# A change to a kernel

A Trainium2 kernel in raw Bass. Each change is traced through the code before it is run; then its result is given, and at the end why.

## The inputs

From the reference program:

~~~python
D_MODEL = 1024
BATCH = 1
SEQ = 256
DEPTH = 2
N_A = DEPTH // 2
N_B = DEPTH - N_A
H_A = 16
NOPE_A = 64
ROPE_A = 32
V_A = 64
Q_LORA = 768
KV_LORA = 256
WIDTH_A = H_A * V_A
QBLOCK = 128
H_B = 16
HD_B = 64
WIDTH_B = H_B * HD_B
MOBA_BLOCK = 256
MOBA_TOPK = 3
QCHUNK = 8
THETA = 10000.0
LN_EPS = 1e-5
RMS_EPS = 1e-6
ALPHA = (2 * DEPTH) ** 0.25
BETA = (8 * DEPTH) ** (-0.25)
DEPTH_2 = 1
EPS = 1e-6
GRID_W = 64
D_MIX = D_MODEL
GLA_HEADS = 4
GLA_DK = 64
GLA_DV = 128
GLA_KEY_WIDTH = GLA_HEADS * GLA_DK
GLA_WIDTH = GLA_HEADS * GLA_DV
GLA_GATE_RANK = 16
GLA_GATE_NORM = 16.0
GLA_CHUNK = 64
ATT_HEADS = 8
ATT_KV_HEADS = 2
ATT_HEAD_DIM = 64
ATT_WIDTH = ATT_HEADS * ATT_HEAD_DIM
ATT_KV_WIDTH = ATT_KV_HEADS * ATT_HEAD_DIM
Q_BLOCK = 128
ROPE_THETA = 10000.0
N_GROUPS = 8
EXPERTS_PER_GROUP = 8
N_EXPERTS = N_GROUPS * EXPERTS_PER_GROUP
TOP_K = 2
D_EXPERT = 512
MOE_BLOCK = 128
D_IN = 2336
_drawn_inputs = setup_inputs
def setup_inputs(seed=0):
    out = dict(first_inputs(seed))
    for name, value in second_inputs(seed + 1).items():
        if name != "x":
            out[name + "_2"] = value
    return out
def setup_inputs(seed=0):
    import zlib
    import numpy as np
    out = dict(_drawn_inputs(seed))
    spreads = {}
    factors = {'mla_q_norm': 8.0,
     'mla_kv_norm': 8.0,
     'gla_up_fwd_bias_2': 3.324,
     'gla_up_bwd_bias_2': 2.951,
     'gla_out_gain_2': 6.815,
     'q_norm_gain_2': 3.028,
     'k_norm_gain_2': 4.171,
     'att_out_gain_2': 3.177,
     'norm2_gain_2': 2.891,
     'b_group_2': 6.954,
     'b_expert_2': 8.0,
     'final_gain_2': 2.834}
    for name, (base, spread) in spreads.items():
        noise = np.random.default_rng([zlib.crc32(name.encode()), seed]).standard_normal(out[name].shape)
        drawn = base * np.exp(spread * noise) if base else spread * noise
        out[name] = __import__('jax').numpy.asarray(drawn.astype(out[name].dtype))
    for name, factor in factors.items():
        out[name] = (out[name] * factor).astype(out[name].dtype)
    return out
~~~

## The kernel

This version passes the check below. Parts that the changes do not touch are left out, as marked.

~~~python
from contextlib import ExitStack
import numpy as np
import concourse.bass as bass
from concourse import mybir
ALU = mybir.AluOpType
ACT = mybir.ActivationFunctionType
AX = mybir.AxisListType
F32 = mybir.dt.float32
F32R = mybir.dt.float32r
BF16 = mybir.dt.bfloat16
I32 = mybir.dt.int32
P = 128
D = 1024
SEQ = 256
TILES = SEQ // P
KD = D // P
# ... lines 17 to 20 left out
HD = 64
# ... lines 22 to 25 left out
RMS_EPS = 1e-6
GH, GDK, GDV = 4, 64, 128
GW = GH * GDK
CHUNK = 64
NCHUNK = SEQ // CHUNK
QH, KVH = 8, 2
NG, EPG = 8, 8
NE = NG * EPG
FE = 512
SLOTS = 32
GROUP = 4
# ... lines 37 to 39 left out
RING = 6
FRONT = 4
FRONT_SLOT = (4, 0, 2, 3)
SLOT = 4096
LAG = 2
BLOCKS = (
# ... lines 46 to 70 left out
def block_of(job):
    name, b, _ = job
# ... lines 73 to 87 left out
GATE_TURNED_AT = {7: 0, 11: 1, 15: 2}
KV_ORDER = [(way, step) for step in range(SEQ // 64 - 1) for way in range(2)]
RSQRT = {}
_at = 0
# ... lines 92 to 98 stand in the diff
GAIN_N1, GAIN_MIX, GAIN_N2, GAIN_ROWS = 0, 8, 16, 24
def shape_constants():
    f = np.float32
    tok = np.arange(SEQ, dtype=f)
# ... lines 103 to 112 left out
    row, col = np.floor(tok / 64).astype(f), (tok % 64).astype(f)
# ... lines 114 to 118 left out
    src, dst = i[:, None], i[None, :]
# ... lines 120 to 138 left out
    at, out = 0, {}
# ... lines 140 to 143 left out
def build(nc, t):
    where, const_cols = const_layout()
    with ExitStack() as ctx:
        def sb(name, shape, dt=F32):
            return ctx.enter_context(nc.sbuf_tensor(name, shape, dt))
        def sem(name):
            return ctx.enter_context(nc.semaphore(name))
        bank = [ctx.enter_context(nc.psum_tensor(f"bank{i}", [P, 512], F32)) for i in range(8)]
# ... lines 152 to 164 left out
        ring = sb("ring", [P, RING, SLOT])
        ring_lo = shared("ring_lo", [P, RING, SLOT], ring_at)
        consts = sb("consts", [P, const_cols])
        res = sb("res", [P, TILES, D])
# ... lines 169 to 171 left out
        expert_area = nc.alloc_sbuf_tensor_at("expert_area", [P, KD * SEQ], F32, offset=xt_at)
        spare_at = aligned()
        spare = sb("spare", [P, 2, SLOT])
        def within_spare(name, shape, at, dt=F32):
# ... lines 176 to 187 left out
        wide = sb("wide", [P, TILES, D])
# ... lines 189 to 192 left out
        early_down = nc.alloc_sbuf_tensor_at("early_down", [P, SLOT], F32, offset=val_at)
# ... lines 194 to 206 left out
        small = sb("small", [P, 512])
# ... lines 208 to 211 left out
        rstd = sb("rstd", [P, RSQRT_COLS])
# ... lines 213 to 219 left out
        def const(name):
            a, n = where[name]
            return consts[:, a:a + n]
# ... lines 223 to 248 left out
        final_row = tmp[:, 1, :]
# ... lines 250 to 257 left out
        hidden_t = unused[:, 1024:1152]
# ... lines 259 to 261 left out
        top1, best1, top1_negative, top2, best2, ratio = (small[:, a:a + 2] for a in (168, 170, 172, 174, 176, 178))
        share, share1, share2 = (small[:, a:a + 2] for a in (180, 182, 184))
        logits = small[:, 0:2 * (NG + NE)].rearrange("p (t n) -> p t n", t=TILES)
        routing = tmp[:, 0, :].rearrange("p (t n) -> p t n", t=TILES)
        g_work, g_low = routing[:, :, 0:NG], routing[:, :, NG:2 * NG]
        work1, hot1, second, work2, chosen, part2 = (routing[:, :, a:a + NE] for a in (16, 80, 144, 208, 272, 336))
        q_scale = small[:, 192:194]
        logit_bank = bank[6:8]
        ranks_in = [bank[6][:, P:P + NE], bank[2][:, 0:NE]]
        counts_in = bank[3][:, 0:NE]
        routed = wide.rearrange("p t (c k) -> p t c k", c=KD)
        last_weighted = tmp[:, 0, 0:4 * P].rearrange("p (e t s) -> p e t s", e=2, t=TILES)
# ... lines 274 to 279 stand in the diff
        x_landed = [sem(f"x_landed{i}") for i in range(3)]
        warm_set = sem("warm_set")
        first_chunk_hi = sem("first_chunk_hi")
        first_chunk_split = sem("first_chunk_split")
# ... lines 284 to 291 left out
        row_landed = sem("row_landed")
# ... lines 293 to 354 left out
        first_gate_up_landed = [sem(f"first_gate_up_landed{i}") for i in range(GROUP)]
        first_down_landed = [sem(f"first_down_landed{i}") for i in range(GROUP)]
        first_part_used = sem("first_part_used")
        second_gate_up_landed = [sem(f"second_gate_up_landed{i}") for i in range(GROUP)]
        second_down_landed = [sem(f"second_down_landed{i}") for i in range(GROUP)]
# ... lines 360 to 368 left out
        hidden_ready = sem("hidden_ready")
        hidden_t_ready = sem("hidden_t_ready")
        down_in_psum = sem("down_in_psum")
# ... lines 372 to 383 stand in the diff
        res_kept = sem("res_kept")
        gates_ready = sem("gates_ready")
        act_chain = sem("act_chain")
        dve_chain = sem("dve_chain")
        out_ready = sem("out_ready")
        out_stored = sem("out_stored")
# ... lines 390 to 470 left out
        def _(sp):
            sp.dma_start(consts[:, 0:P], t["consts"][:, 0:P]).then_inc(ident_landed, 16)
            x_rows = t["x"].rearrange("b (t p) d -> p (b t) d", p=P)
            w_rows = t["mla_w_in"][0][:, 0:512].rearrange("(c p) n -> p c n", p=P)
            for i in range(4):
                if i < 3:
                    part = (slice(0, 256), slice(256, 512), slice(512, D))[i]
                    sp.dma_start(res[:, :, part], x_rows[:, :, part]).then_inc(x_landed[i], 16)
                sp.dma_start(quarter_of(i)[0].rearrange("p (c n) -> p c n", c=2),
                             w_rows[:, 2 * i:2 * i + 2, :]).then_inc(quarter_signal(i), 16)
            def load_small():
                for at, src in ((slice(0, Q_LORA), t["mla_q_norm"]), (slice(Q_LORA, D), t["mla_kv_norm"])):
                    sp.dma_start(latent_row[:, at], src.to_broadcast([P, src.shape[1]])).then_inc(latent_row_landed, 16)
                rows = ((GAIN_N1, t["norm1_gain_2"], 8),
# ... lines 485 to 490 left out
                for dst, src in ((router_b[:, 0:NG], t["b_group_2"]), (router_b[:, NG:], t["b_expert_2"]),
                                 (head_gain[:, 0:HD], t["q_norm_gain_2"]), (head_gain[:, HD:], t["k_norm_gain_2"])):
                    sp.dma_start(dst, src.to_broadcast([P, src.shape[1]])).then_inc(small_landed, 16)
                sp.dma_start(pick_gain[:], t["norm2_gain_2"][0].rearrange("(p c) -> p c", c=KD)).then_inc(
# ... lines 495 to 503 left out
            for b, (name, kc, first, n) in enumerate(BLOCKS):
# ... lines 505 to 510 left out
                dst = ring[:, slot_of(b), 0:kc * n].rearrange("p (c n) -> p c n", c=kc)
                sp.dma_start(dst, src).then_inc(block_landed[b % FRONT], 16)
                if b == 13:
                    load_router()
                if b == 2:
                    load_small()
                    sp.dma_start(consts[:, P:], t["consts"][:, P:]).then_inc(consts_landed, 16)
            def gate_or_up(name, e, dst, signal):
                src = t[name][0, bass.ds(e, 1)].rearrange("e (p c) f -> p (e c f)", c=KD)
                sp.dma_start(dst, src).then_inc(signal, 16)
            def down(e, dst, signal):
                src = t["w_down_2"][0, bass.ds(e, 1)].rearrange("e (p k) n -> p (e k n)", k=4)
                sp.dma_start(dst, src).then_inc(signal, 16)
# ... lines 524 to 533 left out
            def down_taken(count):
                return lambda: sp.wait_ge(down_in_psum, count)
            def load_further_experts(first, rounds, before=0):
                with sp.Fori(0, rounds) as r:
                    for i in range(GROUP):
                        taken = before + first + GROUP * r + (GROUP - 1 + i)
                        load_expert(GROUP * r + (first + GROUP + i), i % 2, hidden_taken(taken), down_taken(taken))
            def load_last_expert():
# ... lines 542 to 558 stand in the diff
                down(1, ring[:, 5, :], first_down_landed[1])
                projected("w_in_2", 4)
                gate_or_up("w_up_2", 0, ring[:, 1, :], first_gate_up_landed[0])
                down(0, ring[:, 2, :], first_down_landed[0])
                sp.wait_ge(decay_in_psum, 2)
                sp.wait_ge(gqa_ready, 2)
                gate_or_up("w_up_2", 3, spare[:, 1, :], first_gate_up_landed[3])
                sp.wait_ge(gla_intra, 2)
                down(2, early_down[:], first_down_landed[2])
                gate_or_up("w_up_2", 1, extra[:, 1, :], first_gate_up_landed[1])
# ... lines 569 to 588 left out
            for part in range(4):
# ... lines 590 to 594 left out
                for k, name in enumerate(("w_gate_2", "w_up_2")):
                    sp.dma_start(ring[:, k, at], t[name][0, 4].rearrange("(p c) f -> p (c f)", c=KD)[:, at]).then_inc(
# ... lines 597 to 617 left out
            for e in range(9, 3 * GROUP):
                load_expert(e, e % 2, hidden_taken(e - 1), down_taken(e - 1))
            load_further_experts(2 * GROUP, ROUNDS - 4)
            for i in range(GROUP - 1):
                e = NE - GROUP + i
                load_expert(e, i % 2, hidden_taken(e - 1), down_taken(e - 1))
            load_last_expert()
            sp.wait_ge(routing_ready, 1)
            most = sp.value_load(largest[0:1, 0:1], min_val=0, max_val=SEQ)
            with sp.If(most > SLOTS):
                with sp.Fori(1, PASSES) as p:
# ... lines 629 to 638 stand in the diff
            def scale_gla_heads(r, n):
                pool.wait_ge(rsqrt_done, n + 1)
                for tile in range(TILES):
                    o = wide[:, tile, 0:512]
# ... lines 643 to 656 left out
            def zero_other_heads():
                pool.wait_ge(proj_in_psum, JOB["moba_w_in", 0, 1] + 1)
                pairs = q_b.rearrange("p (c two) s -> p c two s", two=2)
                for odd in range(2):
                    rows = slice(HD * (1 - odd), HD * (2 - odd))
                    nc.gpsimd.memset(pairs[rows, :, odd, :], 0.0).then_inc(q_b_zeroed, 1)
# ... lines 663 to 673 left out
            for name, (n, a, w) in RSQRT.items():
# ... lines 675 to 679 left out
                nc.gpsimd.tensor_tensor(rstd[:, a:a + w], var[:, a:a + w], power[:, 0:w], ALU.pow).then_inc(
# ... lines 681 to 688 left out
        def _(act):
            def split_first(i):
                w, _, hi = quarter_of(i)
                act.wait_ge(quarter_signal(i), 16)
                if i == 0:
                    nc.scalar.copy(hi[:, 0:512], w[:, 0:512]).then_inc(first_chunk_hi, 1)
                    nc.scalar.copy(hi[:, 512:1024], w[:, 512:1024]).then_inc(hi_ready, 1)
                else:
                    nc.scalar.copy(hi, w).then_inc(hi_ready, 1)
            def split_second(i):
                w, _, hi = quarter_of(i, 1)
                act.wait_ge(second_quarter_signal(i), 16)
                nc.scalar.copy(hi, w).then_inc(hi_ready, 1)
            def turned_hi(i):
                act.wait_ge(tr_in_psum, i + 1)
                nc.scalar.copy(first_part(xt_hi, i), turned_part(i)).then_inc(x_hi_drained, 1)
# ... lines 705 to 712 left out
            def load_row(dst, src, signal):
                act.dma_start(dst, src.rearrange("(a n) -> a n", a=1).to_broadcast([P, src.shape[0]])).then_inc(
                    signal, 16)
# ... lines 716 to 721 left out
            def squares(src, column, spare=tmp[:, 0, :]):
                return nc.scalar.activation(spare[:, 0:src.shape[-1]], src, ACT.Square,
                                            accum_out=small[:, column:column + 1])
            chain = [0]
            def link(ins):
                chain[0] += 1
                ins.then_inc(act_chain, 1)
                act.wait_ge(act_chain, chain[0])
            def split_hi(b, piece, chunks=range(4)):
                k, w, _, hi = piece_of(b, piece)
# ... lines 732 to 930 left out
            def norm1(tile):
                n, a, _ = RSQRT[f"norm1t{tile}"]
                act.wait_ge(rsqrt_done, n + 1)
                return rstd[:, a:a + 1]
            def take_att(b, tile):
                r = norm1(tile)
                src = start_job(("w_in_2", b, tile))
                if b == 0:
                    nc.scalar.mul(z_in[:, tile, :], src[:, 0:32], r)
                    nc.scalar.mul(att_q[:, tile, 0:384], src[:, 32:416], r).then_inc(proj_in_sbuf, 1)
                else:
                    nc.scalar.mul(att_q[:, tile, 384:512], src[:, 0:128], r)
                    nc.scalar.mul(att_kv[:, tile, :], src[:, 128:384], r).then_inc(proj_in_sbuf, 1)
# ... lines 944 to 954 left out
            for tile in range(TILES):
# ... lines 956 to 959 left out
                nc.scalar.activation(log, log, ACT.Ln, bias=const("ones")[:, 0:1]).then_inc(decay_log, 1)
            for tile in range(TILES):
# ... lines 962 to 964 left out
                nc.scalar.mul(gla_qk[:, tile, GW:512], src[:, GW:512], norm1(tile)).then_inc(proj_in_sbuf, 1)
            for tile in range(TILES):
# ... lines 967 to 979 left out
                nc.scalar.mul(val[:, tile, 0:512], src[:], norm1(tile)).then_inc(proj_in_sbuf, 1)
# ... lines 981 to 987 left out
            for tile in range(TILES):
                act.wait_ge(gla_intra, tile + 1)
                o = wide[:, tile, 0:512].rearrange("p (a o e) -> p a o e", a=2, o=2)
                for odd in range(2):
                    src = gla_bank[tile][odd][:, 0:256].rearrange("p (a e) -> p a e", a=2)
                    nc.scalar.copy(o[:, :, odd, :], src).then_inc(gla_copied, 1)
            softmax_groups()
            act.wait_ge(gla_gated, 2)
            for tile in range(TILES):
                act.wait_ge(proj_in_sbuf, JOB["w_out_2", 1, tile] + 1)
                squares(res[:, tile, :], 186 + tile, unused).then_inc(sumsq_done, 1)
                n, a, _ = RSQRT[f"norm2t{tile}"]
                act.wait_ge(rsqrt_done, n + 1)
                nc.scalar.mul(routed[:, tile].rearrange("p c k -> p k c"),
                              res[:, tile, :].rearrange("p (k c) -> p k c", c=KD), rstd[:, a:a + 1]).then_inc(
# ... lines 1003 to 1009 left out
            def silu_gate(n, i):
                act.wait_ge(hidden_in_psum, GROUP * n + (i + 1))
                nc.scalar.activation(act_g, hidden_in[:, 0:P], ACT.Silu).then_inc(silu_done, 1)
            def drain_down(n, i):
                act.wait_ge(down_in_psum, GROUP * n + (i + 1))
                nc.scalar.copy(expert_out[SLOTS * i:SLOTS * i + SLOTS, 0:256], down_in[0:32, :])
                nc.scalar.copy(expert_out[SLOTS * i:SLOTS * i + SLOTS, 256:512],
                               down_in[32:64, :]).then_inc(down_drained_act, 1)
            def expert_rounds(rounds, base):
                with act.Fori(0, rounds) as r:
                    for i in range(GROUP):
                        silu_gate(base + r, i)
                        drain_down(base + r, i)
# ... lines 1023 to 1054 stand in the diff
            def link(ins):
                chain[0] += 1
                ins.then_inc(dve_chain, 1)
                dve.wait_ge(dve_chain, chain[0])
            def rsqrt(name):
                n, a, w = RSQRT[name]
                dve.wait_ge(rsqrt_done, n + 1)
                return rstd[:, a:a + w]
            def ask(name, ins):
                ins.then_inc(rsqrt_asked, 1)
            def variances(name):
                n, a, w = RSQRT[name]
                return var[:, a:a + w]
            tr = [0]
            def drain(dst, gain=None, rows=P, width=512):
# ... lines 1070 to 1075 left out
                else:
                    blocks = width // P
                    ins = nc.vector.tensor_tensor(dst, src, gain.rearrange("p (c a) -> p c a", a=1).to_broadcast(
# ... lines 1079 to 1148 left out
            for k in range(2):
                g = head_gain[:, HD * k:HD * k + HD]
                pairs = g.rearrange("p (d two) -> p d two", two=2)
                scale = HD ** -0.5 if k == 0 else 1.0
                for tile in range(TILES):
# ... lines 1154 to 1156 left out
                    for x in range(2):
                        dst = rope_g[:, 2 * k + 1, at].rearrange("p (d two) -> p d two", two=2)[:, :, x]
# ... lines 1159 to 1469 left out
                    link(rope_b(x, tile, heads, rope_g[:, k, at], rope_g[:, k + 1, at], "pairs", 0))
# ... lines 1471 to 1502 left out
            def mask_scores(tile):
# ... lines 1504 to 1506 left out
                for way in range(2):
                    mask = const("cum_fwd" if way == 0 else "cum_bwd")[:, P:2 * P].bitcast(I32)
                    for odd in range(2):
                        dst = (masked, masked_back)[way][:, tile, :].rearrange("p (a o s) -> p a o s", a=2, o=2)[:, :, odd, :]
# ... lines 1511 to 1565 left out
            def choose(tile):
# ... lines 1567 to 1570 left out
                nc.vector.scalar_tensor_tensor(logits[:, tile, :], logit_bank[tile][:, 0:NG + NE], r, router_b[:],
                                               ALU.mult, ALU.add).then_inc(logits_taken, 1)
# ... lines 1573 to 1592 left out
                nc.vector.scalar_tensor_tensor(chosen[:, tile, :], work2[:, tile, :], best2[:, at], hot1[:, tile, :],
                                               ALU.is_equal, ALU.add).then_inc(mask_ready, 1)
# ... lines 1595 to 1600 left out
            def onehot_of(r, tile):
                nc.vector.tensor_tensor(
                    onehot[:, tile, :].rearrange("p (e s) -> p e s", e=GROUP),
                    const("iota").rearrange("p (e s) -> p e s", e=1).to_broadcast([P, GROUP, SLOTS]),
                    rank[:, tile, bass.ds(GROUP * r, GROUP)].rearrange("p (e s) -> p e s", s=1).to_broadcast(
                        [P, GROUP, SLOTS]), ALU.is_equal).then_inc(onehot_ready, 1)
# ... lines 1607 to 1644 left out
            def hidden_of(x):
                dve.wait_ge(silu_done, x + 1)
                gate_up = [a.rearrange("p (q k) -> p k q", k=4) for a in (act_g, hidden_in[:, P:2 * P])]
                nc.vector.tensor_tensor(hidden.rearrange("p (k q) -> p k q", k=4), *gate_up, ALU.mult).then_inc(
                    hidden_ready, 1)
                dve.wait_ge(hidden_ready, x + 1)
                nc.vector.transpose(hidden_t, hidden).then_inc(hidden_t_ready, 1)
            def drain_down(n, i):
                dve.wait_ge(down_in_psum, GROUP * n + i + 1)
                nc.vector.tensor_copy(expert_out[SLOTS * i:SLOTS * i + SLOTS, 512:768], down_in[64:96, :])
                nc.vector.tensor_copy(expert_out[SLOTS * i:SLOTS * i + SLOTS, 768:1024],
                                      down_in[96:128, :]).then_inc(down_drained_dve, 1)
            def expert_round(r, n, following=True, taken=False):
# ... lines 1658 to 1660 left out
                if following:
                    dve.wait_ge(onehot_ready, 3 * n + 3)
                    onehots(r + 1)
                take_back(n)
# ... lines 1665 to 1670 stand in the diff
                for e in range(2):
                    slots = slice(P - SLOTS * (2 - e), P - SLOTS * (1 - e))
                    for tile in range(TILES):
                        last = nc.vector.tensor_copy(
                            last_weighted[:, e, tile, :].rearrange("p (j s) -> p j s", j=4),
                            weighted[:, tile, slots].rearrange("p (j s) -> p j s", j=1).to_broadcast([P, 4, SLOTS]))
# ... lines 1677 to 1679 left out
                for i in range(GROUP):
                    hidden_of(GROUP * n + i)
                    if i == 0:
                        dve.wait_ge(last_back_in_psum, 1)
# ... lines 1684 to 1692 stand in the diff
            nc.vector.tensor_copy(largest[:], small[:, 190:191]).then_inc(routing_ready, 1)
            dve.wait_ge(gates_exp, 2)
            link(nc.vector.scalar_tensor_tensor(share, ratio, 1.0, g_sum, ALU.add, ALU.mult))
            link(nc.vector.reciprocal(share1, share))
            link(nc.vector.tensor_tensor(share2, share1, ratio, ALU.mult))
# ... lines 1698 to 1701 left out
            link(last)
# ... lines 1703 to 1714 left out
            with dve.If(most > SLOTS):
                dve.wait_ge(final_in_psum, TILES)
                with dve.Fori(1, PASSES) as p:
                    dve.wait_ge(onehot_ready, 3 * ROUNDS * p)
                    nc.vector.tensor_scalar(rank[:], rank[:], -float(SLOTS), None, ALU.add).then_inc(rank_moved, 1)
                    dve.wait_ge(rank_moved, p)
                    onehots(0)
                    with dve.Fori(0, ROUNDS - 1) as r:
# ... lines 1723 to 1753 stand in the diff
            def transposes(blocks):
                n = tr[0]
                if n >= 2:
                    pe.wait_ge(tr_in_sbuf, n - 1)
                for i, x in enumerate(blocks):
                    rows, cols = x.shape[0], x.shape[-1]
                    last = nc.tensor.transpose(tr_bank[n % 2][0:cols, P * i:P * i + rows], x, ident[0:rows, 0:rows])
# ... lines 1761 to 1765 left out
            def project(job, between=()):
# ... lines 1767 to 1769 left out
                _, kc, _, width = BLOCKS[b]
# ... lines 1771 to 1782 left out
            def project_piece(job, piece, chunks=range(4)):
                n = JOB[job]
                tile, b = job[2], block_of(job)
                k, _, lo, hi = piece_of(b, piece)
                per = BLOCKS[b][1] // 2
                lo, hi = (a.rearrange("p (c n) -> p c n", c=per) for a in (lo, hi))
                dst = proj_bank[n % 2][:, 0:BLOCKS[b][3]]
# ... lines 1790 to 1804 left out
            def project_keys(part, tile):
                n = JOB["mla_w_ukv", part, tile]
                k, _, lo, hi = piece_of(block_of(("mla_w_ukv", 0, 0)), part // 2)
# ... lines 1808 to 1829 left out
            def attention_pairs(kind, scores, values, last_job, beside):
                def score(p):
                    h, tile = heads_of(p)
                    keys, dst = keys_of(tile), pair_bank(p)
# ... lines 1834 to 1838 left out
                    for j in range(2):
                        lhs, rhs = scores(h + j, tile, keys)
                        last = nc.tensor.matmul(dst[:, keys * j:keys * j + keys], lhs, rhs, start=(j == 0), stop=(j == 1),
                                                skip_group_check=True)
# ... lines 1843 to 1919 left out
            def first_quarter(i):
                _, lo, hi = (a.rearrange("p (c n) -> p c n", c=2) for a in quarter_of(i))
# ... lines 1922 to 2141 left out
            for tile in range(TILES):
                for h in range(GH):
                    pair, odd = h // 2, h % 2
                    rows = slice(GDK * odd, GDK * odd + GDK)
                    for j in range(2):
                        chunk = 2 * tile + j
                        ways = [(0, chunk - 1)] * (chunk > 0) + [(1, NCHUNK - 2 - chunk)] * (chunk < NCHUNK - 1)
                        for k, (way, step) in enumerate(ways):
                            nc.tensor.matmul(gla_bank[tile][odd][CHUNK * j:CHUNK * j + CHUNK, GDV * pair:GDV * pair + GDV],
# ... lines 2151 to 2153 left out
                                             skip_group_check=True)
            for tile in range(TILES):
                for h in range(GH):
                    pair, odd = h // 2, h % 2
                    last = nc.tensor.matmul(gla_bank[tile][odd][:, GDV * pair:GDV * pair + GDV], masked[:, tile, P * h:P * h + P],
                                            val[:, tile, GDV * h:GDV * h + GDV], start=False, stop=True,
                                            skip_group_check=True)
# ... lines 2161 to 2196 left out
            def pick_first(tile):
                pe.wait_ge(onehot_ready, tile + 1)
                pe.wait_ge(routed_ready, tile + 1)
                for c in range(KD):
                    last = nc.tensor.matmul(bank[c // 4][:, P * (c % 4):P * (c % 4) + P], routed[:, tile, c, :],
                                            onehot[:, tile, :], start=(tile == 0 and c % 4 == 0), stop=(tile == TILES - 1),
                                            skip_group_check=True)
# ... lines 2204 to 2212 left out
            nc.tensor.matmul(ranks_in[1], const("ones"), chosen[:, 0, :], start=True, stop=False, skip_group_check=True)
# ... lines 2214 to 2219 left out
            nc.tensor.matmul(ranks_in[1], const("tri"), chosen[:, 1, :], start=False, stop=True,
                             skip_group_check=True).then_inc(ranks_in_psum, 1)
            for tile in range(TILES):
                last = nc.tensor.matmul(counts_in, const("ones"), chosen[:, tile, :], start=(tile == 0),
                                        stop=(tile == 1))
# ... lines 2225 to 2252 left out
            def down(down_w, chunks):
                w = down_w if isinstance(down_w, list) else [down_w[:, D * k:D * k + D] for k in range(4)]
                for k in chunks:
                    for j in range(4):
                        last = nc.tensor.matmul(down_in[SLOTS * j:SLOTS * j + SLOTS, :],
                                                hidden_t[:, SLOTS * k:SLOTS * k + SLOTS],
                                                w[k][:, 256 * j:256 * j + 256], start=(k == 0), stop=(k == 3))
                if k == 3:
                    last.then_inc(down_in_psum, 1)
            def down_drained(x):
                pe.wait_ge(down_drained_act, x)
                pe.wait_ge(down_drained_dve, x)
# ... lines 2265 to 2276 left out
            def expert(n, i, fixed=None, unsignalled=0):
                x = GROUP * n + i
                gate_up, down_w = gate_up_of(fixed, i), down_of(fixed, i)
# ... lines 2280 to 2299 left out
                if i:
                    down_drained(x)
                down(down_w, range(4))
            def expert_round(n, fixed=None, unsignalled=0):
# ... lines 2304 to 2307 left out
                for i in range(GROUP):
                    expert(n, i, fixed, unsignalled)
                pe.wait_ge(back_ready, n + 1)
                down_drained(GROUP * n + GROUP)
                for k in range(4):
                    tile, half = k // 2, k % 2
# ... lines 2314 to 2319 stand in the diff
                pe.wait_ge(last_weighted_ready, 1)
                for e in range(2):
                    for tile in range(TILES):
# ... lines 2323 to 2328 stand in the diff
                rows = slice(0, SLOTS * 2)
                for tile in range(TILES):
                    for half in range(2):
                        at = slice(512 * half, 512 * half + 512)
# ... lines 2333 to 2364 stand in the diff
            most = pe.value_load(largest[0:1, 0:1], min_val=0, max_val=SEQ)
            with pe.Fori(2, ROUNDS - 1) as r:
# ... lines 2367 to 2372 stand in the diff
def kernel(**inputs):
    import concourse.bacc as bacc
    from concourse.bass_utils import run_bass_kernel_spmd as run
    nc = bacc.Bacc("TRN2", target_bir_lowering=False, num_devices=1,
                   dynamic_dma_scratch_size=1024)
    arrays = {name: np.ascontiguousarray(a) for name, a in inputs.items()}
    arrays["consts"] = np.concatenate(list(shape_constants().values()), axis=1)
# ... lines 2380 to 2384 left out
~~~

## The check

Each version is built for the chip and then run in the instruction-level simulator with its race detector on. The run must end, and the outputs must be finite and agree with the reference within bounds. A version can fail by a data race, a semaphore race, a deadlock, NaN or inf, wrong values, a read of memory that it has not written, or a refusal by the build. The simulator fills memory that was never written with NaN and refuses most reads of bytes that still belong to an earlier tile.

## Change 1, to the kernel above

~~~diff
--- before.py
+++ after.py
@@ -92,7 +92,7 @@
 for _n, (_name, _w) in enumerate((("mla", 4), ("ln0t0", 1), ("ln0t1", 1), ("ln1t0", 1), ("ln1t1", 1),
                                   ("norm1t0", 1), ("norm1t1", 1),
                                   ("qk", 20), ("gla", 8), ("att0", 1), ("att1", 1),
-                                  ("norm2t0", 1), ("norm2t1", 1), ("finalt0", 1), ("finalt1", 1))):
+                                  ("norm2t0", 1), ("norm2t1", 1), ("final", 2))):
     RSQRT[_name] = (_n, _at, _w)
     _at += _w
 RSQRT_COLS = _at
@@ -274,6 +274,12 @@
         last_back = tmp[:, 0, 4 * P:8 * P]
         last_out = [weighted.rearrange("p t s -> p (t s)"), onehot.rearrange("p t s -> p (t s)")]
         final_sum = [[bank[4], bank[5]], [bank[6], bank[7]]]
+        last_down_in = [bank[0][:, 0:P], bank[3][:, 2 * P:3 * P]]
+        gain_row = early_down[0:1, 0:D]
+        last_sum = early_down[:, D:D + 512]
+        square_out = [early_down[:, a:a + 512] for a in (D + 512, 2 * D, 2 * D + 512)]
+        square_dve = early_down[:, 3 * D:3 * D + 512]
+        idle_bank = bank[1]
         hidden_in = bank[2][:, 0:2 * P]
         back_in, down_in = bank[3][:, 0:2 * P], bank[3][:, 2 * P:4 * P]
         late_down = [tmp[:, 1, :], res[:, 0, :], tmp[:, 0, :], res[:, 1, :]]
@@ -372,12 +378,18 @@
         down_drained_act = sem("down_drained_act")
         down_drained_dve = sem("down_drained_dve")
         last_landed = [sem(f"last_landed{i}") for i in range(4)]
+        last_half_in_psum = sem("last_half_in_psum")
+        last_half_act = sem("last_half_act")
+        last_half_dve = sem("last_half_dve")
+        row_in_psum = sem("row_in_psum")
+        row_ready = sem("row_ready")
         last_weighted_ready = sem("last_weighted_ready")
         last_back_in_psum = sem("last_back_in_psum")
         last_back_ready = sem("last_back_ready")
         final_begun = sem("final_begun")
         final_in_psum = sem("final_in_psum")
         final_squared = sem("final_squared")
+        first_half_squared = sem("first_half_squared")
         row_multiplied = sem("row_multiplied")
         out_ready_act = sem("out_ready_act")
         sum_in_psum = sem("sum_in_psum")
@@ -542,17 +554,17 @@
                 e = NE - 1
                 gate_up = ring[:, 3:5, :].rearrange("p m (c f) -> p m c f", c=KD)
                 hidden_taken(e - 1)()
-                src = t["w_gate_2"][0, e].rearrange("(p c) f -> p c f", c=KD)
-                sp.dma_start(gate_up[:, 0], src).then_inc(last_landed[0], 16)
-                src = t["w_up_2"][0, e].rearrange("(p c) f -> p c f", c=KD)
                 for half in range(2):
                     at = slice(4 * half, 4 * half + 4)
-                    sp.dma_start(gate_up[:, 1, at], src[:, at]).then_inc(last_landed[half], 16)
+                    for k, name in enumerate(("w_gate_2", "w_up_2")):
+                        src = t[name][0, e].rearrange("(p c) f -> p c f", c=KD)
+                        sp.dma_start(gate_up[:, k, at], src[:, at]).then_inc(last_landed[half], 16)
                 down_taken(e - 1)()
-                src = t["w_down_2"][0, e].rearrange("(p k) n -> p (k n)", k=4)
+                src = t["w_down_2"][0, e].rearrange("(p k) n -> p k n", k=4)
+                dst = ring[:, 2, :].rearrange("p (k n) -> p k n", k=4)
                 for half in range(2):
-                    at = slice(2048 * half, 2048 * half + 2048)
-                    sp.dma_start(ring[:, 2, at], src[:, at]).then_inc(last_landed[2 + half], 16)
+                    at = slice(512 * half, 512 * half + 512)
+                    sp.dma_start(dst[:, :, at], src[:, :, at]).then_inc(last_landed[2 + half], 16)
             def load_first_experts():
                 projected("w_in_2", 3)
                 gate_or_up("w_gate_2", 0, ring[:, 0, :], first_gate_up_landed[0])
@@ -629,10 +641,9 @@
                     for e in range(GROUP):
                         load_expert(e, e % 2, hidden_taken(NE * p + (e - 1)), down_taken(NE * p + (e - 1)))
                     load_further_experts(0, ROUNDS - 1, NE * p)
-            for n, (tile, at) in enumerate(((0, 0), (0, 512), (1, 512))):
-                half = slice(at, at + 512)
-                sp.wait_ge(out_ready, n + 1)
-                sp.dma_start(t["out"][0, tile * P:(tile + 1) * P, half], wide[:, tile, half]).then_inc(out_stored, 16)
+            for tile in range(TILES):
+                sp.wait_ge(out_ready, tile + 1)
+                sp.dma_start(t["out"][0, tile * P:(tile + 1) * P, 512:D], wide[:, tile, 512:D]).then_inc(out_stored, 16)
             sp.wait_ge(out_stored, 16 * 4)
         @block.gpsimd
         def _(pool):
@@ -1023,32 +1034,41 @@
             expert_rounds(ROUNDS - 1, 0)
             act.wait_ge(routing_ready, 1)
             most = act.value_load(largest[0:1, 0:1], min_val=0, max_val=SEQ)
-            load_row(final_row, t["final_gain_2"], row_landed)
+            act.dma_start(gain_row, t["final_gain_2"].rearrange("(a n) -> a n", a=1)).then_inc(row_landed, 16)
             for i in range(GROUP):
                 silu_gate(ROUNDS - 1, i)
                 if i < 2:
                     drain_down(ROUNDS - 1, i)
-                else:
+                elif i == 2:
                     act.wait_ge(down_in_psum, NE - GROUP + i + 1)
-                    nc.scalar.copy(last_out[i - 2][0:64, :], down_in[0:64, :]).then_inc(down_drained_act, 1)
+                    nc.scalar.copy(last_out[0][0:64, :], down_in[0:64, :]).then_inc(down_drained_act, 1)
+            def final_squares(tile, half):
+                return nc.scalar.activation(square_out[2 * half + tile], final_sum[tile][half][:], ACT.Square,
+                                            accum_out=small[:, 144 + 2 * half + tile:145 + 2 * half + tile])
+            act.wait_ge(last_half_in_psum, 1)
+            nc.scalar.copy(last_out[1][0:64, 0:P], last_down_in[0][0:64, :]).then_inc(last_half_act, 1)
+            def first_half_squares(multiplied):
+                final_squares(0, 0).then_inc(first_half_squared, 1)
+                act.wait_ge(row_multiplied, multiplied + 1)
+                final_squares(1, 0).then_inc(first_half_squared, 1)
+            act.wait_ge(final_in_psum, 1)
+            first_half_squares(0)
+            act.wait_ge(down_in_psum, NE)
+            nc.scalar.copy(last_out[1][0:64, P:2 * P], last_down_in[1][0:64, :]).then_inc(down_drained_act, 1)
             with act.If(most > SLOTS):
                 with act.Fori(1, PASSES) as p:
                     expert_rounds(ROUNDS, ROUNDS * p)
                 act.wait_ge(sum_in_psum, ALL_SUMS)
-            for tile in range(TILES):
-                act.wait_ge(final_in_psum, tile + 1)
-                if tile:
-                    act.wait_ge(row_multiplied, 1)
-                for half in range(2):
-                    k = 2 * tile + half
-                    last = nc.scalar.activation(expert_area[:, 512 * k:512 * k + 512], final_sum[tile][half][:],
-                                                ACT.Square, accum_out=small[:, 144 + k:145 + k])
-                last.then_inc(final_squared, 1)
-            n, a, _ = RSQRT["finalt1"]
+                first_half_squares(2)
+            act.wait_ge(final_in_psum, 2)
+            final_squares(0, 1).then_inc(final_squared, 1)
+            n, a, _ = RSQRT["final"]
             act.wait_ge(rsqrt_done, n + 1)
-            nc.scalar.mul(wide[:, 1, 0:512], wide[:, 1, 0:512], rstd[:, a:a + 1]).then_inc(out_ready_act, 1)
-            act.wait_ge(out_ready_act, 1)
-            act.dma_start(t["out"][0, P:2 * P, 0:512], wide[:, 1, 0:512]).then_inc(out_stored, 16)
+            for tile in range(TILES):
+                nc.scalar.mul(wide[:, tile, 0:512], res[:, tile, 0:512], rstd[:, a + tile:a + tile + 1]).then_inc(
+                    out_ready_act, 1)
+                act.wait_ge(out_ready_act, tile + 1)
+                act.dma_start(t["out"][0, tile * P:(tile + 1) * P, 0:512], wide[:, tile, 0:512]).then_inc(out_stored, 16)
         @block.vector
         def _(dve):
             chain = [0]
@@ -1665,6 +1685,12 @@
                 for i in range(GROUP):
                     hidden_of(GROUP * n + i)
                     drain_down(n, i)
+            def first_half_multiplied(squared):
+                for tile in (1, 0):
+                    if tile == 0:
+                        dve.wait_ge(first_half_squared, squared + 1)
+                    nc.vector.tensor_tensor(res[:, tile, 0:512], final_sum[tile][0][:], final_row[:, 0:512],
+                                            ALU.mult).then_inc(row_multiplied, 1)
             def last_round(n):
                 weights(n, n)
                 dve.wait_ge(onehot_ready, 3 * n + 3)
@@ -1684,9 +1710,19 @@
                         nc.vector.tensor_copy(last_back, bank[0][:]).then_inc(last_back_ready, 1)
                     if i < 2:
                         drain_down(n, i)
-                    else:
+                        dve.wait_ge(row_in_psum, i + 1)
+                        nc.vector.tensor_copy(final_row[:, 512 * i:512 * i + 512], idle_bank[:]).then_inc(row_ready, 1)
+                    elif i == 2:
                         dve.wait_ge(down_in_psum, GROUP * n + i + 1)
-                        nc.vector.tensor_copy(last_out[i - 2][64:P, :], down_in[64:P, :]).then_inc(down_drained_dve, 1)
+                        nc.vector.tensor_copy(last_out[0][64:P, :], down_in[64:P, :]).then_inc(down_drained_dve, 1)
+                dve.wait_ge(last_half_in_psum, 1)
+                nc.vector.tensor_copy(last_out[1][64:P, 0:P], last_down_in[0][64:P, :]).then_inc(last_half_dve, 1)
+                dve.wait_ge(final_in_psum, 1)
+                dve.wait_ge(row_ready, 2)
+                first_half_multiplied(0)
+                dve.wait_ge(down_in_psum, NE)
+                nc.vector.tensor_copy(last_out[1][64:P, P:2 * P], last_down_in[1][64:P, :]).then_inc(
+                    down_drained_dve, 1)
             take_picked(0)
             dve.wait_ge(total_in_psum, 1)
             link(nc.vector.tensor_reduce(small[:, 190:191], counts_in, AX.X, ALU.max))
@@ -1723,31 +1759,19 @@
                         expert_round(r, ROUNDS * p + r)
                     expert_round(ROUNDS - 1, ROUNDS * p + (ROUNDS - 1), False)
                 dve.wait_ge(sum_in_psum, ALL_SUMS)
-            def ask_final(tile):
-                dve.wait_ge(final_squared, tile + 1)
-                a = 144 + 2 * tile
-                link(nc.vector.tensor_tensor(small[:, 148 + tile:149 + tile], small[:, a:a + 1], small[:, a + 1:a + 2],
-                                             ALU.add))
-                ask(f"finalt{tile}", nc.vector.tensor_scalar(variances(f"finalt{tile}"), small[:, 148 + tile:149 + tile],
-                                                             1 / D, RMS_EPS, ALU.mult, ALU.add))
-            dve.wait_ge(row_landed, 16)
+                first_half_multiplied(2)
             dve.wait_ge(final_in_psum, 2)
-            for half in range(2):
-                at = slice(512 * half, 512 * half + 512)
-                last = nc.vector.tensor_tensor(wide[:, 1, at], final_sum[1][half][:], final_row[:, at], ALU.mult)
-            last.then_inc(row_multiplied, 1)
-            def scaled_half(half, r):
-                at = slice(512 * half, 512 * half + 512)
-                nc.vector.scalar_tensor_tensor(wide[:, 0, at], final_sum[0][half][:], r, final_row[:, at],
-                                               ALU.mult, ALU.mult).then_inc(out_ready, 1)
-            ask_final(0)
-            r = rsqrt("finalt0")
-            scaled_half(0, r)
-            ask_final(1)
-            scaled_half(1, r)
-            r = rsqrt("finalt1")
-            dve.wait_ge(row_multiplied, 1)
-            nc.vector.tensor_scalar(wide[:, 1, 512:1024], wide[:, 1, 512:1024], r, None, ALU.mult).then_inc(out_ready, 1)
+            link(nc.vector.tensor_copy(last_sum, final_sum[1][1][:]))
+            nc.vector.tensor_tensor_reduce(square_dve, last_sum, final_sum[1][1][:], 1.0, 0.0, ALU.mult,
+                                           ALU.add, small[:, 147:148])
+            dve.wait_ge(final_squared, 1)
+            link(nc.vector.tensor_tensor(small[:, 148:150], small[:, 144:146], small[:, 146:148], ALU.add))
+            ask("final", nc.vector.tensor_scalar(variances("final"), small[:, 148:150], 1 / D, RMS_EPS, ALU.mult,
+                                                 ALU.add))
+            r = rsqrt("final")
+            for tile in range(TILES):
+                nc.vector.scalar_tensor_tensor(wide[:, tile, 512:D], final_sum[tile][1][:], r[:, tile:tile + 1],
+                                               final_row[:, 512:D], ALU.mult, ALU.mult).then_inc(out_ready, 1)
         @block.tensor
         def _(pe):
             tr = [0]
@@ -2314,6 +2338,13 @@
                     nc.tensor.matmul(final_sum[tile][half][:], back[:, P * tile:P * tile + P],
                                      expert_out[:, 512 * half:512 * half + 512], start=False, stop=False,
                                      skip_group_check=True).then_inc(sum_in_psum, 1)
+            def row_broadcast(half):
+                nc.tensor.matmul(idle_bank[:], const("ones")[0:1, :], gain_row[:, 512 * half:512 * half + 512],
+                                 start=True, stop=True).then_inc(row_in_psum, 1)
+            def stay_awake(n):
+                pairs = consts[:, 0:2 * P].bitcast(BF16)
+                for _ in range(n):
+                    nc.tensor.matmul(idle_bank[:], pairs[:, 0:P], pairs, start=True, stop=True)
             def last_round(n):
                 pick_tokens(n)
                 expert(n, 0)
@@ -2323,6 +2354,8 @@
                         k = TILES * e + tile
                         last = nc.tensor.transpose(bank[0][:, P * k:P * k + P], last_weighted[:, e, tile, :], ident)
                 last.then_inc(last_back_in_psum, 1)
+                pe.wait_ge(row_landed, 16)
+                row_broadcast(0)
                 expert(n, 1)
                 pe.wait_ge(back_ready, n + 1)
                 down_drained(GROUP * n + 2)
@@ -2333,32 +2366,58 @@
                         last = nc.tensor.matmul(final_sum[tile][half][:], back[rows, P * tile:P * tile + P],
                                                 expert_out[rows, at], start=False, stop=False, skip_group_check=True)
                 last.then_inc(final_begun, 1)
-                def packed_sums(e):
+                pe.wait_ge(row_ready, 1)
+                row_broadcast(1)
+                def packed_sums():
                     pe.wait_ge(last_back_ready, 1)
-                    down_drained(GROUP * n + e + 3)
+                    down_drained(GROUP * n + 3)
                     for turn in range(2):
-                        pe.wait_ge(final_begun, 2 * e + turn + 1)
+                        pe.wait_ge(final_begun, turn + 1)
                         for tile, j in ((0, turn), (0, 2 + turn), (1, 1 - turn), (1, 3 - turn)):
                             rows = slice(SLOTS * j, SLOTS * j + SLOTS)
                             last = nc.tensor.matmul(final_sum[tile][j // 2][:, 256 * (j % 2):256 * (j % 2) + 256],
-                                                    last_back[rows, P * (2 * e + tile):P * (2 * e + tile) + P],
-                                                    last_out[e][rows, :], start=False, stop=(e == 1 and turn == 1),
+                                                    last_back[rows, P * tile:P * tile + P],
+                                                    last_out[0][rows, :], start=False, stop=False,
                                                     skip_group_check=True)
-                            if e and turn and j >= 2:
-                                last.then_inc(final_in_psum, 1)
-                        if not (e and turn):
-                            last.then_inc(final_begun, 1)
+                        last.then_inc(final_begun, 1)
+                def last_down(half):
+                    pe.wait_ge(last_landed[2 + half], 16)
+                    w = ring[:, 2, :].rearrange("p (k n) -> p k n", k=4)
+                    for k in range(4):
+                        for j in range(4):
+                            at = 512 * half + P * j
+                            last = nc.tensor.matmul(last_down_in[half][SLOTS * j:SLOTS * j + SLOTS, :],
+                                                    hidden_t[:, SLOTS * k:SLOTS * k + SLOTS], w[:, k, at:at + P],
+                                                    start=(k == 0), stop=(k == 3))
+                    last.then_inc((last_half_in_psum, down_in_psum)[half], 1)
+                def last_sums(half):
+                    if half == 0:
+                        pe.wait_ge(last_half_act, 1)
+                        pe.wait_ge(last_half_dve, 1)
+                    else:
+                        down_drained(GROUP * n + GROUP)
+                    for turn in range(4):
+                        pe.wait_ge(final_begun, 3 + 3 * half + turn)
+                        for tile in range(TILES):
+                            j = (turn + 2 * tile) % 4
+                            rows = slice(SLOTS * j, SLOTS * j + SLOTS)
+                            last = nc.tensor.matmul(final_sum[tile][half][:, P * j:P * j + P],
+                                                    last_back[rows, P * (2 + tile):P * (2 + tile) + P],
+                                                    last_out[1][rows, P * half:P * half + P], start=False,
+                                                    stop=(turn == 3), skip_group_check=True)
+                        last.then_inc(final_in_psum if turn == 3 else final_begun, 1)
                 expert(n, 2)
-                packed_sums(0)
+                packed_sums()
                 i, x = GROUP - 1, GROUP * n + GROUP - 1
                 for half in range(2):
-                    pe.wait_ge(last_landed[half], 16 * (2 - half))
+                    pe.wait_ge(last_landed[half], 32)
                     gate_and_up(i, ring[:, 3:5, :], range(4 * half, 4 * half + 4))
+                    if half == 0:
+                        stay_awake(10)
                 hidden_turned(x)
                 for half in range(2):
-                    pe.wait_ge(last_landed[2 + half], 16)
-                    down(ring[:, 2, :], (2 * half, 2 * half + 1))
-                packed_sums(1)
+                    last_down(half)
+                    last_sums(half)
             for n in range(2):
                 expert_round(n, fixed=n)
             pe.wait_ge(routing_ready, 1)
@@ -2367,6 +2426,8 @@
                 expert_round(r)
             last_round(ROUNDS - 1)
             with pe.If(most > SLOTS):
+                pe.wait_ge(first_half_squared, 2)
+                pe.wait_ge(row_multiplied, 2)
                 with pe.Fori(1, PASSES) as p:
                     with pe.Fori(0, ROUNDS) as r:
                         expert_round(ROUNDS * p + r, unsignalled=1)
~~~

### Trace

1. Hunks in order.
 - `RSQRT`: `finalt0`, `finalt1` become `("final", 2)`.
 - New views: `last_down_in` (bank 0 columns 0:128, bank 3 columns 256:384), `gain_row`, `last_sum`, `square_out`, `square_dve` in `early_down`, and `idle_bank` = bank 1.
 - Six new semaphores: `last_half_in_psum`, `last_half_act`, `last_half_dve`, `row_in_psum`, `row_ready`, `first_half_squared`.
 - `load_last_expert`: gate and up split by chunk half, down by column half, on `last_landed[0..3]`.
 - SP output: only columns 512:D of each tile.
 - ACT tail: gain row as one row, half-wise drains, squares of three quarters, two scalings and two stores.
 - DVE: `first_half_multiplied`, row copies into `final_row`, half drains, squares of the fourth quarter by `tensor_tensor_reduce`, one `ask("final")`.
 - PE: `row_broadcast`, `stay_awake`, `packed_sums` for expert 2 only, `last_down`, `last_sums`, and two waits in the `If`.

2. RSQRT. Counting entries: mla 0, four ln entries 1 to 4, norm1 5 and 6, qk 7, gla 8, att 9 and 10, norm2 11 and 12, final 13. `ask("final", ...)` is the single ask for it, and `rstd[:, a:a+2]` has width 2. `power[:, 0:w]` already serves width 20. Closed, except that lines 675-679 of the pool loop are left out.

3. Scratch in `early_down`, 4096 floats wide: `gain_row` 0:1024, `last_sum` 1024:1536, `square_out` 1536:3072, `square_dve` 3072:3584. All fit and none overlap. Does the gain DMA overwrite weights of expert 2 still being read? ACT issues it after `expert_rounds(ROUNDS - 1, 0)`, whose drains wait for `down_in_psum` of those rounds, so round 0 has long finished. Closed.

4. Last expert's loads. `last_landed[0]` and `[1]` each receive two DMAs, 32 in all, and PE waits `last_landed[half], 32`, the full sum. Down halves receive 16 each and `last_down` waits 16. The slices `[P, 4, 512]` agree on both sides. Closed.

5. Row broadcast. PE waits `row_landed, 16`, writes bank 1 from K=1 operands, `row_in_psum` 1. DVE at i=0 drains expert 0, waits for 1, copies, `row_ready` 1. PE waits `row_ready, 1` before `row_broadcast(1)`. DVE at i=1 drains first, so PE's `down_drained(GROUP * n + 2)` is met before DVE waits for `row_in_psum` 2. No cycle. Bank 1 earlier held picked tokens; `expert(n, 0)` consumes them after their drain.

6. `stay_awake(10)` overwrites bank 1. Could DVE still be copying the second half row? PE has passed `down_drained(GROUP * n + 3)` in `packed_sums`, and that DVE increment stands after the i=1 row copy on the FIFO queue. The written values are never read as results. What `consts[:, P:2 * P]` holds is in a left-out line, so whether its halves are finite as bf16 cannot be settled.

7. `final_begun` by hand. After the first sums: 1. `packed_sums` turn 0 waits 1, makes 2; turn 1 waits 2, makes 3. `last_sums(0)` waits 3, 4, 5, 6; turns 0 to 2 make 4, 5, 6 and turn 3 raises `final_in_psum` to 1. `last_sums(1)` waits 6, 7, 8, 9, making 7, 8, 9 and `final_in_psum` 2. Within a turn the two tiles go to different banks, and different row tiles of one bank are separated by the waits. The Trainium skill requires exactly that separation. Closed.

8. Layout of the last down. `last_down(half)` puts output columns 512*half+128*j on partitions 32j, columns 0:128. The copies put it in `last_out[1][.., P*half]` for the second half and 0:P for the first. `last_sums` adds rows 32j into `final_sum[tile][half][:, P*j:P*j+P]`. For half 1, j=2 this is global column 768, matching `at`. Bank 0's transposes were copied out before PE passed `last_back_ready`. Each quadrant has its own start at k=0. Values agree.

9. Bank conflicts at the end. ACT reads bank 4 first while DVE reads bank 6; DVE takes bank 4 after `first_half_squared` 1, and ACT takes bank 6 after `row_multiplied` 1. PE meanwhile writes bank 3, then banks 5 and 7. In bank 3 ACT reads partitions 0:64 and DVE 64:128, different quadrants. After `final_in_psum` 2, ACT reads bank 5 and DVE bank 7; DVE's later read of bank 5 follows `final_squared`. Closed.

10. The `If`. PE waits for 2 and 2 before adding to the sums. Afterwards `first_half_squares(2)` waits `row_multiplied` 3 and DVE waits `first_half_squared` 3; each is produced by the other's first instruction. `down_drained_act` and `_dve` still rise by four in the last round. No deadlock.

11. Sum of squares on DVE. `link(nc.vector.tensor_copy(last_sum, ...))` puts a wait between the copy and its reader, so `last_sum` is safe. Next, `nc.vector.tensor_tensor_reduce(square_dve, last_sum, final_sum[1][1][:], 1.0, 0.0, ALU.mult, ALU.add, small[:, 147:148])` writes column 147. It has neither `link` nor `then_inc`. Who orders that write before the add over `small[:, 146:148]`?

12. The only line between is `dve.wait_ge(final_squared, 1)`. Its increment comes from ACT's `final_squares(0, 1)`, which waits only for `final_in_psum` 2 and depends on nothing that the reduce does. The wait can already be met when DVE reaches it. So DVE issues the add with no completion signal from the reduce.

13. Does DVE's queue order suffice? The Trainium skill's VectorE page says no: the drain between ops does not make a same-engine read-after-write safe, and a `[P,1]` statistic read by the next op was measured stale. A sequencer wait on another semaphore is not an intervening DVE op. The surrounding code agrees: `link(nc.vector.reciprocal(share1, share))`, `dve.wait_ge(hidden_ready, x + 1)` and `dve.wait_ge(row_ready, 2)` all wait on DVE's own results. Column 147 is the one that lacks this.

14. Neighbours. The following add is linked before `tensor_scalar` reads 148:150. Columns 144 to 146 come from ACT before `final_squared`. `res[:, tile, 0:512]` reaches ACT through the ask and `rsqrt_done`. Outputs: two SP stores and two ACT stores give `out_stored` 64. These close.

15. Weighing. The unordered write and read of `small[:, 147:148]` stand on the path of every run, whether or not the `If` is taken. The bf16 view in step 6 is only an unsettled point. The forecast is that the race detector reports the reduce's accumulator write against the next DVE add, a data race in SBUF.

Verdict before the run: it fails with a data race (chance of passing: 9 in 100).

### Result

The version failed with a data race.

~~~text
RaceCondition: Single-core race (core 0)
READ(small) without proper synchronization with prior op WRITE(small) which is DVE instruction #1011, but this READ is only synchronized with DVE instructions through #1010.
Prior Instruction I-2649 : DVE TENSOR_TENSOR_REDUCE wait:S[dve_chain]>=89 out=[dt.float32@early_down_64_set+3072:[[4096, 128], [1, 512]], dt.float32@small_set+147:[[512, 128], [1, 1]]] in=[dt.float32@early_down_64_set+1024:[[4096, 128], [1, 512]], dt.float32@bank7_set:[[512, 128], [1, 512]], 0, 1] isa_opcode=174 verify=True op_name=TENSOR_TENSOR_REDUCE rd1_en=True subdim=0 shape=CustomDveShape.TTSS imm2=0.0 row=2 perf_max=0 stateful=False 
Current Instruction I-2651 : DVE TensorTensor wait:S[final_squared]>=1 out=[dt.float32@small_set+148:[[512, 128], [1, 2]]] in=[dt.float32@small_set+144:[[512, 128], [1, 2]], dt.float32@small_set+146:[[512, 128], [1, 2]]] op=AluOpType.add  update:S[dve_chain]++1
~~~

## Trying a fix

Steps 11 to 13 found this fault: DVE instruction #1011, the `TENSOR_TENSOR_REDUCE` I-2649, writes `small` column 147; I-2651 reads columns 146 to 147, synchronized only through #1010. `link` on the reduce supplies the missing completion wait. The other printed tail reads have theirs.

~~~diff
--- before.py
+++ after.py
@@ -1763,6 +1763,6 @@
             dve.wait_ge(final_in_psum, 2)
             link(nc.vector.tensor_copy(last_sum, final_sum[1][1][:]))
-            nc.vector.tensor_tensor_reduce(square_dve, last_sum, final_sum[1][1][:], 1.0, 0.0, ALU.mult,
-                                           ALU.add, small[:, 147:148])
+            link(nc.vector.tensor_tensor_reduce(square_dve, last_sum, final_sum[1][1][:], 1.0, 0.0, ALU.mult,
+                                                ALU.add, small[:, 147:148]))
             dve.wait_ge(final_squared, 1)
             link(nc.vector.tensor_tensor(small[:, 148:150], small[:, 144:146], small[:, 146:148], ALU.add))
~~~

The reduce now raises `dve_chain`, and DVE waits for that count before the add, so column 147 is complete. `link` keeps its own Python count, and these calls stand outside the `Fori`, so the later wait shifts with it and no deadlock arises. ACT needs nothing from the reduce to raise `final_squared`. What remains is a later fault that the stop at I-2651 may have hidden, in the scalings, the stores or the values, and the unsettled bf16 view of step 6. Chance of passing: 87 in 100.

The patched version passed the check.

The run confirms that the completion wait on the reduce removes the reported race, and that the rest of the tail passes the check with it; the patched version was not run on a chip. The patch cures the fault. It keeps every part of the change and holds back only the add, which needs column 147 anyway. By the code, a `then_inc` on the reduce to a semaphore of its own, with its wait placed after `dve.wait_ge(final_squared, 1)`, would serve too; that form was not run.

## Why change 1 failed

The deciding rule is the Trainium skill's VectorE page: the DRAIN does not make a same-engine read-after-write safe. It reports stale reads of a `[P,1]` statistic used as the next op's scalar operand, and of a just-written tile tail. Before the change, ACT computed all four sums of squares and raised `final_squared` once for each tile, after that tile's two sums, so the wait in `ask_final` covered both columns that its add read.

A chip could therefore add a stale column 147 and scale tile 1 wrongly. This exact pair on a chip is not run, and a late `final_squared` could hide it.

The trace in hindsight. The forecast before the first run was right. Steps 11 to 13 decided it, and they hold.

Step 6 left open what `consts[:, P:2 * P]` holds as bf16. The patched version keeps `stay_awake` and passes, which settles the doubt for the simulator only. Steps 2 and 5 rest partly on left-out lines, the pool loop and the drain of the picked tokens; the run of the patched version raises no objection to either.

To carry over. When a change adds a VectorE instruction whose result, a `[P,1]` sum or a tile, the next VectorE instruction reads, check for a wait between them on the writer's own increment or on one that is ordered after the writer's completion. A wait on another engine's semaphore does not order the two unless that engine's increment is ordered after the writer's completion.
